# Packed byte one-hot masks in PSUM and SBUF, with scale and subtract fused on the Vector engine

A Trainium2 kernel in Tile, reviewed for correctness before it was run.

## The reference

~~~python
import numpy as np
def setup_inputs():
    batch, seq_len, vocab = 8, 1024, 8192
    logits = np.random.randn(batch, seq_len, vocab).astype(np.float32)
    labels = np.random.randint(0, vocab, (batch, seq_len)).astype(np.int32)
    return {
        "logits": logits,
        "labels": labels,
    }
def reference(logits: np.ndarray, labels: np.ndarray) -> np.ndarray:
    logits_max = np.max(logits, axis=-1, keepdims=True)
    exp_logits = np.exp(logits - logits_max)
    softmax = exp_logits / np.sum(exp_logits, axis=-1, keepdims=True)
    batch, seq_len, vocab = logits.shape
    one_hot = np.zeros_like(logits)
    batch_idx = np.arange(batch)[:, None]
    seq_idx = np.arange(seq_len)[None, :]
    one_hot[batch_idx, seq_idx, labels] = 1.0
    return (softmax - one_hot).astype(np.float32)
import numpy as _np_drawn
_drawn = setup_inputs
def setup_inputs():
    _np_drawn.random.seed(115843249)
    return _drawn()
~~~

## The kernel before

This version passed the check below.

~~~python
from contextlib import ExitStack
import concourse.bass as bass
import concourse.tile as tile
from concourse import mybir
from concourse._compat import with_exitstack
P = 128
G = 2
SLOTS = 3
LOADS = "r" * 7 + "w" * 22 + "rrr"
STORES = "rr" + "w" * 22 + "r" * 8
ORDER = "b" * 32
POOLED = 2048
@with_exitstack
def kernel_body(
    ctx: ExitStack,
    tc: tile.TileContext,
    logits: bass.AP,
    labels: bass.AP,
    out: bass.AP,
):
    nc = tc.nc
    fp32 = mybir.dt.float32
    i32 = mybir.dt.int32
    i16 = mybir.dt.int16
    Act = mybir.ActivationFunctionType
    Alu = mybir.AluOpType
    x_nv = logits.flatten_outer_dims()
    o_nv = out.flatten_outer_dims()
    N, V = x_nv.shape
    T = N // P
    B = T // G
    lab_bp = labels.rearrange("a b -> (a b)").rearrange("(b q) -> b q", q=G * P)
    x_b = x_nv.rearrange("(b p j) v -> b p j v", p=P, j=G)
    o_b = o_nv.rearrange("(b p j) v -> b p j v", p=P, j=G)
    const = ctx.enter_context(tc.tile_pool(name="const", bufs=1))
    psum = ctx.enter_context(tc.tile_pool(name="psum", bufs=1, space=bass.MemoryType.PSUM))
    X = const.tile([P, SLOTS, G, V], fp32)
    lab_raw = const.tile([B, G * P], labels.dtype)
    lab_f = X[:B, SLOTS - 1, G - 1, V // 2 : V // 2 + G * P].rearrange("b (j p) -> b j p", j=G)
    ident = const.tile([B, B], fp32)
    lab = const.tile([P, G, B], fp32)
    hot = const.tile([P, G, POOLED], mybir.dt.bfloat16)
    cols_pool = const.tile([P, POOLED], i16)
    m, s, r = (const.tile([P, T], fp32, name=n) for n in ("m", "s", "r"))
    iota = psum.tile([P, V], i16)
    lab_ps = iota[:].bitcast(fp32)[:, :T].rearrange("p (j b) -> p j b", j=G)
    with tc.tile_critical():
        sem = tc.alloc_semaphore
        got = [[sem(f"got{i}{q}") for q in range(2)] for i in range(SLOTS)]
        put = [[sem(f"put{i}{q}") for q in range(2)] for i in range(SLOTS)]
        lab_got, dve, act, pe, pool = (sem(n) for n in ("lab_got", "dve", "act", "pe", "pool"))
        count = {}
        def run(engine, waits, counter, method, **operands):
            waits = list(dict.fromkeys(waits))
            for w in waits[:-1]:
                engine.wait_ge(*w)
            instruction = getattr(engine, method)(**operands)
            for w in waits[-1:]:
                instruction._wait_ge(*w)
            step = 16 if method == "dma_start" else 1
            instruction.then_inc(counter, step)
            count[counter.name] = count.get(counter.name, 0) + step
            return counter, count[counter.name]
        w_raw = run(nc.scalar, [], lab_got, "dma_start", out=lab_raw[:], in_=lab_bp)
        w = run(nc.gpsimd, [], pool, "memset", ap=ident[:], constant=0.0)
        w_ident = run(
            nc.gpsimd, [w], pool, "affine_select",
            out=ident[:], in_=ident[:], compare_op=Alu.not_equal, fill=1.0,
            base=0, pattern=[[-1, B]], channel_multiplier=1,
        )
        made = X[:, SLOTS - 1, G - 1, :].bitcast(i16)[:, :V]
        w_made = run(
            nc.gpsimd, [], pool, "iota", out=made, pattern=[[1, V]], base=0, channel_multiplier=0
        )
        w_cols = run(
            nc.gpsimd, [], pool, "iota",
            out=cols_pool[:], pattern=[[1, POOLED]], base=V - POOLED, channel_multiplier=0,
        )
        step = mybir.dt.size(labels.dtype) // 4
        lab32 = lab_raw[:].bitcast(i32).rearrange("b (p j s) -> b j p s", j=G, s=step)
        w_lab = run(nc.vector, [w_raw], dve, "tensor_copy", out=lab_f, in_=lab32[:, :, :, 0])
        for j in range(G):
            w = run(
                nc.tensor, [w_ident, w_lab], pe, "transpose",
                out=lab_ps[:, j, :], in_=lab_f[:, j, :], identity=ident[:],
            )
        w_turned = run(nc.vector, [w], dve, "tensor_copy", out=lab[:], in_=lab_ps)
        w_iota = run(
            nc.vector, [w_turned, w_made], dve, "tensor_scalar",
            out=iota[:].bitcast(i32), in0=made.bitcast(i32), scalar1=0, scalar2=None, op0=Alu.bitwise_or,
        )
        every, rows = slice(0, P), slice(0, G)
        PIECES = {
            "r": [(every, slice(j, j + 1)) for j in range(G)],
            "h": [(slice(i, P, 2), rows) for i in range(2)],
            "w": [(every, rows)],
        }
        def meets(a, b):
            sets = [[set(range(*d.indices(n))) for d, n in zip(p, (P, G))] for p in (a, b)]
            return all(x & y for x, y in zip(*sets))
        loaded, stored, finished = {}, {}, []
        last_made = [((every, slice(G - 1, G)), w_iota)]
        def load(b):
            loaded[b] = []
            before = stored.get(b - SLOTS, last_made if b == SLOTS - 1 else [])
            for q, piece in enumerate(PIECES[LOADS[b]]):
                ps, js = piece
                free = [w for other, w in before if meets(piece, other)]
                w = run(
                    nc.sync, free, got[b % SLOTS][q], "dma_start",
                    out=X[ps, b % SLOTS, js, :], in_=x_b[b, ps, js, :],
                )
                loaded[b].append((piece, w))
        def store(t):
            b, j = divmod(t, G)
            stored.setdefault(b, [])
            for q, piece in enumerate(PIECES[STORES[b]]):
                ps, js = piece
                if js.stop != j + 1:
                    continue
                w = run(
                    nc.scalar, finished[t], put[b % SLOTS][q], "dma_start",
                    out=o_b[b, ps, js, :], in_=X[ps, b % SLOTS, js, :],
                )
                stored[b].append((piece, w))
        def row(t):
            return X[:, t // G % SLOTS, t % G, :]
        def arrivals(t):
            b, j = divmod(t, G)
            return [w for piece, w in loaded[b] if meets(piece, (every, slice(j, j + 1)))]
        maxima = {}
        def label(t):
            return lab[:, t % G, t // G : t // G + 1]
        def row_max(t):
            if t not in maxima:
                maxima[t] = run(
                    nc.vector, arrivals(t), dve, "tensor_reduce",
                    out=m[:, t : t + 1], in_=row(t), axis=mybir.AxisListType.X, op=Alu.max, negate=True,
                )
        last_pool = [w_cols, w_turned]
        def one_hot(t):
            last_pool[:] = [run(
                nc.gpsimd, last_pool, pool, "tensor_scalar",
                out=hot[:, t % G, :], in0=cols_pool[:], scalar1=label(t), scalar2=None, op0=Alu.is_equal,
            )]
        def scale_pool(t, w, c):
            x = row(t)[:, c]
            return run(
                nc.gpsimd, [w], pool, "tensor_scalar",
                out=x, in0=x, scalar1=r[:, t : t + 1], scalar2=None, op0=Alu.mult,
            )
        def subtract_pool(t, w, c):
            x = row(t)[:, c]
            last_pool[:] = [run(
                nc.gpsimd, last_pool + [w], pool, "tensor_tensor",
                out=x, in0=x, in1=hot[:, t % G, :], op=Alu.subtract,
            )]
            return last_pool[0]
        def row_exp(t):
            x = row(t)
            return run(
                nc.scalar, [maxima[t]], act, "activation",
                out=x, in_=x, func=Act.Exp, bias=m[:, t : t + 1], scale=1.0, accum_out=s[:, t : t + 1],
            )
        def row_recip(t, w):
            return run(nc.vector, [w], dve, "reciprocal", out=r[:, t : t + 1], in_=s[:, t : t + 1])
        def scale_act(t, w, c):
            x = row(t)[:, c]
            return run(
                nc.scalar, [w], act, "activation",
                out=x, in_=x, func=Act.Copy, bias=0.0, scale=r[:, t : t + 1],
            )
        def scale_dve(t, w, c):
            x = row(t)[:, c]
            return run(
                nc.vector, [w], dve, "tensor_scalar",
                out=x, in0=x, scalar1=r[:, t : t + 1], scalar2=None, op0=Alu.mult,
            )
        def subtract(t, w, c):
            x = row(t)[:, c]
            return run(
                nc.vector, [w], dve, "scalar_tensor_tensor",
                out=x, in0=iota[:, c], scalar=label(t), in1=x,
                op0=Alu.is_equal, op1=Alu.subtract, reverse1=True,
            )
        def by_row(t):
            w_sum = row_recip(t, row_exp(t))
            if (t + 1) // G in loaded:
                row_max(t + 1)
            if t > 0 and t - 1 not in issued:
                store(t - 1)
                issued.append(t - 1)
            n = 1 if t + 1 < T else 2
            cols = [slice(i * V // n, (i + 1) * V // n) for i in range(n)]
            scaled = [scale_act(t, w_sum, c) for c in cols]
            for c, w in zip(cols, scaled):
                w = subtract(t, w, c)
            finished.append([w])
        CUT = V - POOLED
        mine, pooled = slice(0, CUT), slice(CUT, V)
        def by_block(b):
            t, u = G * b, G * b + 1
            one_hot(t)
            one_hot(u)
            row_max(t)
            w_exp = row_exp(t)
            row_max(u)
            t_sum = row_recip(t, w_exp)
            w_exp = row_exp(u)
            w = scale_pool(t, t_sum, pooled)
            t_pool = subtract_pool(t, w, pooled)
            w = scale_dve(t, t_sum, mine)
            subtract(t, w, slice(0, CUT // 2))
            u_sum = row_recip(u, w_exp)
            finished.append([subtract(t, w, slice(CUT // 2, CUT)), t_pool])
            pieces = [slice(0, 2048), slice(2048, 4096), slice(4096, CUT)]
            scaled = [scale_act(u, u_sum, c) for c in [pieces[0], pooled] + pieces[1:]]
            u_pool = subtract_pool(u, scaled.pop(1), pooled)
            for c, w in zip(pieces, scaled):
                w = subtract(u, w, c)
            finished.append([w, u_pool])
            for i in (t, u):
                store(i)
                issued.append(i)
        issued = []
        for b in range(SLOTS):
            load(b)
        row_max(0)
        for b in range(B):
            if ORDER[b] == "b":
                if b and ORDER[b - 1] == "r" and G * b - 1 not in issued:
                    store(G * b - 1)
                    issued.append(G * b - 1)
                by_block(b)
            else:
                row_max(G * b)
                for t in range(G * b, G * b + G):
                    by_row(t)
            while len(loaded) < min(B, SLOTS + len(issued) // G):
                load(len(loaded))
        if T - 1 not in issued:
            store(T - 1)
        for b in range(B - SLOTS, B):
            for _, w in stored[b]:
                nc.scalar.wait_ge(*w)
_INS = ['logits', 'labels']
_OUTS = [((8, 1024, 8192), 'float32')]
def kernel(**inputs):
    import numpy as _np
    import concourse.bacc as _bacc
    import concourse.tile as _tile
    from concourse import mybir as _mybir
    from concourse.bass_utils import run_bass_kernel_spmd as _run
    nc = _bacc.Bacc("TRN2", target_bir_lowering=False, num_devices=1)
    arrays, args = {}, []
    for name in _INS:
        a = _np.ascontiguousarray(inputs[name])
        if a.dtype.kind in "iu":
            a = a.astype(_np.int64)
        arrays[f"in_{name}_dram"] = a
        args.append(nc.dram_tensor(f"in_{name}_dram", a.shape, _mybir.dt.from_np(a.dtype), kind="ExternalInput").ap())
    for i, (shape, dtype) in enumerate(_OUTS):
        dt = _mybir.dt.from_np(_np.dtype(dtype))
        args.append(nc.dram_tensor(f"out_{i}_dram", shape, dt, kind="ExternalOutput").ap())
    with _tile.TileContext(nc) as tc:
        kernel_body(tc, *args)
    r = _run(nc, [arrays], core_ids=[0])
    got = tuple(r.results[0][f"out_{i}_dram"] for i in range(len(_OUTS)))
    return got[0]
~~~

## The change

The change replaces the column-index compare over all 8192 columns with a one-hot mask built four columns at a time. Each int32 word covers four columns, and the word that holds the label gets the fp8 bit pattern of 1.0 in the right byte, so the mask can be re-read as fp8 bytes. VectorE then finishes its 6144 columns of a row in one `scalar_tensor_tensor` that scales by `r` and subtracts the mask. GpSimd subtracts its own mask from the last 2048 columns, and the unused per-row schedule is removed.

~~~diff
--- before.py
+++ after.py
@@ -7,10 +7,11 @@
 G = 2
 SLOTS = 3
 LOADS = "r" * 7 + "w" * 22 + "rrr"
 STORES = "rr" + "w" * 22 + "r" * 8
-ORDER = "b" * 32
 POOLED = 2048
+ONE = 56.0
+BYTE = mybir.dt.float8e4
 @with_exitstack
 def kernel_body(
     ctx: ExitStack,
     tc: tile.TileContext,
@@ -38,13 +39,16 @@
     lab_raw = const.tile([B, G * P], labels.dtype)
     lab_f = X[:B, SLOTS - 1, G - 1, V // 2 : V // 2 + G * P].rearrange("b (j p) -> b j p", j=G)
     ident = const.tile([B, B], fp32)
     lab = const.tile([P, G, B], fp32)
-    hot = const.tile([P, G, POOLED], mybir.dt.bfloat16)
-    cols_pool = const.tile([P, POOLED], i16)
+    hot_pool = const.tile([P, G, POOLED // 4], i32)
+    words = const.tile([P, V // 4], i16)
+    lab_i = const.tile([P, G, B], i32)
+    low = const.tile([P, G, B], i32)
+    place = const.tile([P, G, B], fp32)
     m, s, r = (const.tile([P, T], fp32, name=n) for n in ("m", "s", "r"))
-    iota = psum.tile([P, V], i16)
-    lab_ps = iota[:].bitcast(fp32)[:, :T].rearrange("p (j b) -> p j b", j=G)
+    hot = psum.tile([P, G, (V - POOLED) // 4], i32)
+    lab_ps = hot[:, 0, :T].bitcast(fp32).rearrange("p (j b) -> p j b", j=G)
     with tc.tile_critical():
         sem = tc.alloc_semaphore
         got = [[sem(f"got{i}{q}") for q in range(2)] for i in range(SLOTS)]
         put = [[sem(f"put{i}{q}") for q in range(2)] for i in range(SLOTS)]
@@ -67,15 +71,10 @@
             nc.gpsimd, [w], pool, "affine_select",
             out=ident[:], in_=ident[:], compare_op=Alu.not_equal, fill=1.0,
             base=0, pattern=[[-1, B]], channel_multiplier=1,
         )
-        made = X[:, SLOTS - 1, G - 1, :].bitcast(i16)[:, :V]
-        w_made = run(
-            nc.gpsimd, [], pool, "iota", out=made, pattern=[[1, V]], base=0, channel_multiplier=0
-        )
-        w_cols = run(
-            nc.gpsimd, [], pool, "iota",
-            out=cols_pool[:], pattern=[[1, POOLED]], base=V - POOLED, channel_multiplier=0,
+        w_words = run(
+            nc.gpsimd, [], pool, "iota", out=words[:], pattern=[[1, V // 4]], base=0, channel_multiplier=0
         )
         step = mybir.dt.size(labels.dtype) // 4
         lab32 = lab_raw[:].bitcast(i32).rearrange("b (p j s) -> b j p s", j=G, s=step)
         w_lab = run(nc.vector, [w_raw], dve, "tensor_copy", out=lab_f, in_=lab32[:, :, :, 0])
@@ -83,13 +82,21 @@
             w = run(
                 nc.tensor, [w_ident, w_lab], pe, "transpose",
                 out=lab_ps[:, j, :], in_=lab_f[:, j, :], identity=ident[:],
             )
-        w_turned = run(nc.vector, [w], dve, "tensor_copy", out=lab[:], in_=lab_ps)
-        w_iota = run(
-            nc.vector, [w_turned, w_made], dve, "tensor_scalar",
-            out=iota[:].bitcast(i32), in0=made.bitcast(i32), scalar1=0, scalar2=None, op0=Alu.bitwise_or,
-        )
+        w_turned = run(nc.vector, [w], dve, "tensor_copy", out=lab_i[:], in_=lab_ps)
+        def small(w, out, in0, scalar1, scalar2, op0, op1):
+            return run(
+                nc.vector, [w], dve, "tensor_scalar",
+                out=out[:], in0=in0[:], scalar1=scalar1, scalar2=scalar2, op0=op0, op1=op1,
+            )
+        w = small(w_turned, low, lab_i, 1, None, Alu.bitwise_and, Alu.bypass)
+        w = small(w, place, low, 255.0 * ONE, ONE, Alu.mult, Alu.add)
+        w = small(w, low, lab_i, 2, None, Alu.bitwise_and, Alu.bypass)
+        w = small(w, lab, low, 32767.5, 1.0, Alu.mult, Alu.add)
+        w = run(nc.vector, [w], dve, "tensor_tensor", out=place[:], in0=place[:], in1=lab[:], op=Alu.mult)
+        w = small(w, low, lab_i, 2, None, Alu.logical_shift_right, Alu.bypass)
+        w_lab = run(nc.vector, [w], dve, "tensor_copy", out=lab[:], in_=low[:])
         every, rows = slice(0, P), slice(0, G)
         PIECES = {
             "r": [(every, slice(j, j + 1)) for j in range(G)],
             "h": [(slice(i, P, 2), rows) for i in range(2)],
@@ -98,9 +105,9 @@
         def meets(a, b):
             sets = [[set(range(*d.indices(n))) for d, n in zip(p, (P, G))] for p in (a, b)]
             return all(x & y for x, y in zip(*sets))
         loaded, stored, finished = {}, {}, []
-        last_made = [((every, slice(G - 1, G)), w_iota)]
+        last_made = [((every, slice(G - 1, G)), w_turned)]
         def load(b):
             loaded[b] = []
             before = stored.get(b - SLOTS, last_made if b == SLOTS - 1 else [])
             for q, piece in enumerate(PIECES[LOADS[b]]):
@@ -136,27 +143,41 @@
                 maxima[t] = run(
                     nc.vector, arrivals(t), dve, "tensor_reduce",
                     out=m[:, t : t + 1], in_=row(t), axis=mybir.AxisListType.X, op=Alu.max, negate=True,
                 )
-        last_pool = [w_cols, w_turned]
-        def one_hot(t):
-            last_pool[:] = [run(
-                nc.gpsimd, last_pool, pool, "tensor_scalar",
-                out=hot[:, t % G, :], in0=cols_pool[:], scalar1=label(t), scalar2=None, op0=Alu.is_equal,
-            )]
-        def scale_pool(t, w, c):
-            x = row(t)[:, c]
+        last_pool = [w_words, w_lab]
+        PART = (V - POOLED) // 4
+        def one_hot(engine, counter, waits, t, out, c):
+            j, b = t % G, t // G
+            return run(
+                engine, waits, counter, "tensor_scalar",
+                out=out, in0=words[:, c], scalar1=lab[:, j, b : b + 1], scalar2=place[:, j, b : b + 1],
+                op0=Alu.is_equal, op1=Alu.mult,
+            )
+        def one_hot_pool(t):
+            last_pool[:] = [one_hot(nc.gpsimd, pool, last_pool, t, hot_pool[:, t % G, :], slice(PART, V // 4))]
+        def scale_pool(t, w):
+            x = row(t)[:, pooled]
             return run(
                 nc.gpsimd, [w], pool, "tensor_scalar",
                 out=x, in0=x, scalar1=r[:, t : t + 1], scalar2=None, op0=Alu.mult,
             )
-        def subtract_pool(t, w, c):
-            x = row(t)[:, c]
+        def subtract_pool(t, w):
+            x = row(t)[:, pooled]
             last_pool[:] = [run(
                 nc.gpsimd, last_pool + [w], pool, "tensor_tensor",
-                out=x, in0=x, in1=hot[:, t % G, :], op=Alu.subtract,
+                out=x, in0=x, in1=hot_pool[:, t % G, :].bitcast(BYTE), op=Alu.subtract,
             )]
             return last_pool[0]
+        def one_hot_dve(t):
+            return one_hot(nc.vector, dve, [w_words, w_lab], t, hot[:, t % G, :], slice(0, PART))
+        def finish_dve(t, waits):
+            x = row(t)[:, mine]
+            return run(
+                nc.vector, waits, dve, "scalar_tensor_tensor",
+                out=x, in0=x, scalar=r[:, t : t + 1], in1=hot[:, t % G, :].bitcast(BYTE),
+                op0=Alu.mult, op1=Alu.subtract,
+            )
         def row_exp(t):
             x = row(t)
             return run(
                 nc.scalar, [maxima[t]], act, "activation",
@@ -169,78 +190,34 @@
             return run(
                 nc.scalar, [w], act, "activation",
                 out=x, in_=x, func=Act.Copy, bias=0.0, scale=r[:, t : t + 1],
             )
-        def scale_dve(t, w, c):
-            x = row(t)[:, c]
-            return run(
-                nc.vector, [w], dve, "tensor_scalar",
-                out=x, in0=x, scalar1=r[:, t : t + 1], scalar2=None, op0=Alu.mult,
-            )
-        def subtract(t, w, c):
-            x = row(t)[:, c]
-            return run(
-                nc.vector, [w], dve, "scalar_tensor_tensor",
-                out=x, in0=iota[:, c], scalar=label(t), in1=x,
-                op0=Alu.is_equal, op1=Alu.subtract, reverse1=True,
-            )
-        def by_row(t):
-            w_sum = row_recip(t, row_exp(t))
-            if (t + 1) // G in loaded:
-                row_max(t + 1)
-            if t > 0 and t - 1 not in issued:
-                store(t - 1)
-                issued.append(t - 1)
-            n = 1 if t + 1 < T else 2
-            cols = [slice(i * V // n, (i + 1) * V // n) for i in range(n)]
-            scaled = [scale_act(t, w_sum, c) for c in cols]
-            for c, w in zip(cols, scaled):
-                w = subtract(t, w, c)
-            finished.append([w])
         CUT = V - POOLED
         mine, pooled = slice(0, CUT), slice(CUT, V)
         def by_block(b):
             t, u = G * b, G * b + 1
-            one_hot(t)
-            one_hot(u)
+            one_hot_pool(t)
+            one_hot_pool(u)
+            t_hot = one_hot_dve(t)
+            u_hot = one_hot_dve(u)
             row_max(t)
             w_exp = row_exp(t)
             row_max(u)
             t_sum = row_recip(t, w_exp)
             w_exp = row_exp(u)
-            w = scale_pool(t, t_sum, pooled)
-            t_pool = subtract_pool(t, w, pooled)
-            w = scale_dve(t, t_sum, mine)
-            subtract(t, w, slice(0, CUT // 2))
+            t_pool = subtract_pool(t, scale_pool(t, t_sum))
+            finished.append([finish_dve(t, [t_hot, t_sum]), t_pool])
             u_sum = row_recip(u, w_exp)
-            finished.append([subtract(t, w, slice(CUT // 2, CUT)), t_pool])
-            pieces = [slice(0, 2048), slice(2048, 4096), slice(4096, CUT)]
-            scaled = [scale_act(u, u_sum, c) for c in [pieces[0], pooled] + pieces[1:]]
-            u_pool = subtract_pool(u, scaled.pop(1), pooled)
-            for c, w in zip(pieces, scaled):
-                w = subtract(u, w, c)
-            finished.append([w, u_pool])
+            u_pool = subtract_pool(u, scale_act(u, u_sum, pooled))
+            finished.append([finish_dve(u, [u_hot, u_sum]), u_pool])
             for i in (t, u):
                 store(i)
-                issued.append(i)
-        issued = []
         for b in range(SLOTS):
             load(b)
-        row_max(0)
         for b in range(B):
-            if ORDER[b] == "b":
-                if b and ORDER[b - 1] == "r" and G * b - 1 not in issued:
-                    store(G * b - 1)
-                    issued.append(G * b - 1)
-                by_block(b)
-            else:
-                row_max(G * b)
-                for t in range(G * b, G * b + G):
-                    by_row(t)
-            while len(loaded) < min(B, SLOTS + len(issued) // G):
-                load(len(loaded))
-        if T - 1 not in issued:
-            store(T - 1)
+            by_block(b)
+            if b + SLOTS < B:
+                load(b + SLOTS)
         for b in range(B - SLOTS, B):
             for _, w in stored[b]:
                 nc.scalar.wait_ge(*w)
 _INS = ['logits', 'labels']
~~~

## The check

The check is the build for the chip, then a run in the instruction-level simulator with its race detector on. The run must end, and the outputs must be finite and agree with the reference within bounds. The ways it can end:

A. it passes
B. a data race: two accesses to the same memory (SBUF, PSUM or DRAM) that nothing orders, a PSUM bank conflict among them
C. a semaphore race: a wait that different increments can meet, or an increment or clear that is not ordered with a wait and can change what the wait sees
D. deadlock or hang: instructions wait on each other for ever, whether the build finds the cycle, the simulator stops, or the run times out
E. NaN or inf turns up in an output or on the way
F. wrong values: finite, but they differ from the reference by more than the check allows
G. a read of memory that was never written or still holds another tile's data, or an access out of bounds
H. the build refuses the kernel: no space, an operand or instruction that the hardware rules do not allow, or a check of the builder such as low-precision accumulation
I. the chip stops the program with an error

## The review, before the run

**Mask arithmetic.** `ONE = 56.0` is 0x38, which is 1.0 in an fp8 with four exponent bits and bias 7.
- `low & 1` gives 0 or 1, so `place` is 56 or 14280 + 56 = 14336 = 56·256.
- `low & 2` gives 0 or 2, so the second factor is 1 or 65535 + 1 = 65536.
- The largest product is 56·2^24 = 939524096. It is exact in fp32 and below 2^31.
- `lab` ends as label >> 2, in 0..2047, and `words` holds 0..2047 in i16. The label's byte is label & 3, little-endian.

**Shapes.** `PART` = 1536. The VectorE mask is 1536 words = 6144 bytes = `mine`. The pool mask uses words 1536..2047, which are columns 6144..8191 = `pooled`.

**Space.** `hot` in PSUM takes 2·6144 = 12288 bytes, six banks, one row per three banks. SBUF is about 208.8 kB per partition against about 212.1 kB before, so it shrinks.

**PSUM rules.** VectorE writes `hot` as i32, a 4-byte dtype, and reads it back as fp8. The Trainium skill's PSUM page allows reads of any dtype. `finish_dve` has one PSUM input and one SBUF input. After setup only VectorE touches PSUM, so no bank is shared between engines.

**Setup ordering.**
- The transposes write `lab_ps`, and `w_turned` waits on PE.
- Each `small` step waits for the one before it, which covers the reuse of `low` and `lab`.
- `one_hot_dve` waits for the final `w_lab`, so it overwrites `lab_ps` only after it was read.
- `last_made` now names `w_turned`, which follows PE's read of `lab_f`. The load of slot 2, row 1 is therefore safe, and the old `made` scratch is gone.

**GpSimd.** `last_pool` chains the masks and subtracts. The next block's `one_hot_pool(t)` waits for the last `subtract_pool(u)`. The first wait is `pool` ≥ 3 (memset, affine_select, iota) plus `w_lab`, which also covers `place`.

**X rows.**
- `finish_dve(t, [t_hot, t_sum])` follows the reciprocal, which waited for Exp.
- After Exp, the GpSimd and ScalarE compute instructions touch only `pooled`, which is disjoint from `mine`.
- `finished[t]` holds both the dve and the pool tick. A "w" store waits only on row u's ticks, and these imply row t's: the dve counter runs in order and `subtract_pool(u)` waits on `subtract_pool(t)`.

**Trips.** `load(b + SLOTS)` runs after `by_block(b)` has filled `stored[b]`, so 3 + 29 = 32 loads are issued. ScalarE's stores wait on finishes that need only ScalarE work issued earlier, so there is no cycle.

**Least trusted place.** `one_hot_dve` waits on `[w_words, w_lab]` in every block, so it names no tick of the previous block's readers.
- For row t, `finish_dve(u)` waits for `u_sum`, a dve count later than `finish_dve(t)`. The write to `hot[:, 0, :]` is therefore ordered by a semaphore.
- For row u, the previous `finish_dve(u)` reads `hot[:, 1, :]`. Only the next `one_hot_dve(t)` lies between it and the overwrite, and no wait covers it.
- This is write-after-read on one in-order queue, with a whole 1536-element instruction between. The skill's VectorE page reports same-engine read-after-write as the unsafe case, and here the read-after-write carries `u_hot`. A detector that ignores program order would flag this spot.

**Builder risks.** New forms are the fp8 operand on a GpSimd `tensor_tensor`, two pointer scalars with an i32 result, and `bitwise_and` with immediates 1 and 2 and an explicit `Alu.bypass`. The pointer scalars share fp32, and the bitwise operands are i32 on both sides. Nothing in the code or pages forbids any of these.

**Numerics.** Every mask word is written before it is read. The result is exp·r − 1 or exp·r − 0.

Chances: A 0.66, B 0.17, C 0.01, D 0.02, E 0.01, F 0.05, G 0.01, H 0.06, I 0.01.

Forecast: A

## The result

The version failed with a data race.

~~~text
RaceCondition: Single-core race (core 0)
WRITE(hot_73) without proper synchronization with prior op READ(hot_73) which is DVE instruction #17, but this WRITE is only synchronized with DVE instructions through #16.
Prior Instruction I-123 : DVE TensorScalarPtr wait:S[dve]>=16 out=[dt.float32@X_61_set+8192:[[49152, 128], [1, 6144]]] in=[dt.float32@X_61_set+8192:[[49152, 128], [1, 6144]], dt.float32@r_72_set+1:[[64, 128], [1, 1]], dt.float8e4@hot_73_set+6144:[[12288, 128], [1, 6144]]] op0=AluOpType.mult reverse0=False op1=AluOpType.subtract reverse1=False apply_transpose=False is_tensor_scalar_addr=False is_scalar_tensor_tensor=True is_tensor_tensor_scan=False negate_second_output=False  update:S[dve]++1
Current Instruction I-135 : DVE TensorScalarPtr wait:S[dve]>=9 out=[dt.int32@hot_73_set+1536:[[3072, 128], [1, 1536]]] in=[dt.int16@words_66_set:[[2048, 128], [1, 1536]], dt.float32@lab_64_set+33:[[64, 128], [1, 1]], dt.float32@place_69_set+33:[[64, 128], [1, 1]]] op0=AluOpType.is_equal reverse0=False op1=AluOpType.mult reverse1=False apply_transpose=False is_tensor_scalar_addr=False is_scalar_tensor_tensor=False is_tensor_tensor_scan=False negate_second_output=False  update:S[dve]++1
~~~

## The repair

A later version passed the same check. Against the failing version:

~~~diff
--- before.py
+++ after.py
@@ -168,15 +168,17 @@
                 out=x, in0=x, in1=hot_pool[:, t % G, :].bitcast(BYTE), op=Alu.subtract,
             )]
             return last_pool[0]
+        used = {}
         def one_hot_dve(t):
-            return one_hot(nc.vector, dve, [w_words, w_lab], t, hot[:, t % G, :], slice(0, PART))
+            return one_hot(nc.vector, dve, used.get(t % G, [w_words, w_lab]), t, hot[:, t % G, :], slice(0, PART))
         def finish_dve(t, waits):
             x = row(t)[:, mine]
-            return run(
+            used[t % G] = [run(
                 nc.vector, waits, dve, "scalar_tensor_tensor",
                 out=x, in0=x, scalar=r[:, t : t + 1], in1=hot[:, t % G, :].bitcast(BYTE),
                 op0=Alu.mult, op1=Alu.subtract,
-            )
+            )]
+            return used[t % G][0]
         def row_exp(t):
             x = row(t)
             return run(
~~~

## Why

**The fault.** Each block rewrites both rows of the PSUM mask `hot`, but the rewrite waits only on setup ticks:

`return one_hot(nc.vector, dve, [w_words, w_lab], t, hot[:, t % G, :], slice(0, PART))`

Neither `w_words` nor `w_lab` names the previous block's `finish_dve`, which reads the same row as `in1=hot[:, t % G, :].bitcast(BYTE)`.

**Counting the dve ticks.** Setup makes nine increments:
- the label copy (1)
- `w_turned` (2)
- `low`, `place`, `low`, `lab` (3 to 6)
- the `tensor_tensor` (7)
- the shift (8)
- the copy into `lab` (9)

So `w_lab` is dve ≥ 9, which is the `wait:S[dve]>=9` of the current instruction.

Block 0 then runs:
- `one_hot_dve(0)` 10 and `one_hot_dve(1)` 11
- the two `row_max` reductions 12 and 13
- the reciprocal for row t 14
- `finish_dve(0)` 15
- the reciprocal for row u 16
- `finish_dve(1)` 17

The prior instruction, DVE #17 with `wait:S[dve]>=16`, is `finish_dve(1)`.

Block 1 opens with `one_hot_dve(2)`, tick 18, and `one_hot_dve(3)`, tick 19. The current instruction reads `lab_64_set+33`. With 32 columns per `j`, that is j = 1, b = 1, so t = 3. It writes i32 offset 1536, which is byte 6144. The prior read begins at fp8 offset 6144, the same byte.

**Why only row u.** Before `one_hot_dve(3)`, the highest dve value VectorE has waited for is 16, in `finish_dve(1)`. That covers tick 15, so the rewrite of row 0 by `one_hot_dve(2)` is ordered. It does not cover tick 17, and this gives the message "only synchronized with DVE instructions through #16". Each block adds eight ticks, so by the code the same gap returns in every later block. The tool stopped at the first.

**The repair.** `used[t % G] = [run(` stores the tick of the last reader of each mask row. `used.get(t % G, [w_words, w_lab])` makes the next rewrite wait on it. `one_hot_dve(3)` now waits for dve ≥ 17 and `one_hot_dve(2)` for dve ≥ 15. For the second, the wait at 16 already gave the order, so row 0 gains nothing new.

Replacing the setup waits in later blocks loses nothing. VectorE waited on `w_words` in block 0, and any dve value of 15 or more implies 9. `return used[t % G][0]` only preserves the return value that `finished` needs. The new wait names an earlier instruction of the same queue, so it adds no cycle.

This is a cure, not a silencing. It adds a completion wait on the true last reader and leaves the buffers and the arithmetic as they were. The repaired version passed the check.

**Not settled.** No run shows wrong values from the race. The failing version's output was never compared, although the repaired version, with the same mask arithmetic, agreed with the reference.

## On a chip

Nothing shown proves harm on a chip: this is write-after-read on one in-order VectorE queue, with another whole VectorE instruction between reader and writer. The Trainium skill's VectorE page measures stale data for a same-engine read-after-write and reports that one intervening VectorE op removes it, but it gives no measurement for write-after-read. That the checker alone objects here is therefore likely but an inference.

## The review in hindsight

The review named the exact cause under its least trusted place: "Only the next `one_hot_dve(t)` lies between it and the overwrite, and no wait covers it." It then gave B 0.17 and forecast A.

What went wrong is the weight given to a true statement: "This is write-after-read on one in-order queue, with a whole 1536-element instruction between." That argues about likely harm on silicon, while the question was whether the detector accepts the order. "A detector that ignores program order would flag this spot" left the deciding point open, and the forecast assumed that program order counts.

The code pointed the other way. VectorE's other same-engine hazards are covered by a wait on its own counter: the chained `small` steps and `finish_dve(t, [t_hot, t_sum])` carry one directly, and row 0 is covered by tick 16. The matching GpSimd mask carries the tick of its last reader through `last_pool`. Row u of `hot` was the one place with no such tick, and counting gives 17 needed against 16 waited for.

## What to carry to other kernels

When a constant buffer becomes one that is rewritten on every trip, give the rewrite a wait on the last reader of the previous trip, even if both run on the same engine. In this run the race detector did not take VectorE's program order as synchronisation for a write-after-read; it went by the waits. Count the counter value at the last read and the highest value the writer's engine has waited for, for each row separately, since one row may be covered by an unrelated wait and the next may not.
